# A change to a kernel

A Trainium2 kernel in raw Bass. Each change is traced through the code before it is run; then its result is given, and at the end why.

## The inputs

From the reference program:

~~~python
D_MODEL = 1024
BATCH = 1
SEQ = 1024
DEPTH = 1
HEAD_DIM = 64
FOX_HEADS = 8
DIL_GROUPS = ((128, 1), (512, 4), (2048, 16))
DIL_HEADS_PER_GROUP = 4
DIL_HEADS = DIL_HEADS_PER_GROUP * len(DIL_GROUPS)
D_FF = 4 * D_MODEL
ROPE_THETA = 500000.0
ROPE_DIM = HEAD_DIM // 4
Q_BLOCK = 128
EPS = 1e-6
NEG_INF = -1e30
FOX_W = FOX_HEADS * HEAD_DIM
DIL_W = DIL_HEADS * HEAD_DIM
DIL_OUT_W = DIL_HEADS_PER_GROUP * HEAD_DIM
IN_SPLIT_SIZES = (FOX_W, FOX_W, FOX_W, FOX_HEADS, DIL_W, DIL_W, DIL_W, D_MODEL, D_MODEL)
D_IN = sum(IN_SPLIT_SIZES)
kernel_name = 'hybrid_fox_dilated_gated_block'
_drawn_inputs = setup_inputs
def setup_inputs(seed: int = 0) -> dict:
    key = jax.random.key(seed)
    ks = jax.random.split(key, 12)
    f32 = jnp.float32
    def nrm(k, shape, fan_in):
        return jax.random.normal(k, shape, f32) * (fan_in ** -0.5)
    return {
        'x': jax.random.normal(ks[0], (BATCH, SEQ, D_MODEL), f32),
        'norm_attn_g': 1.0 + 0.02 * jax.random.normal(ks[1], (DEPTH, D_MODEL), f32),
        'w_in': nrm(ks[2], (DEPTH, D_MODEL, D_IN), D_MODEL),
        'b_forget': 2.0 + 0.5 * jax.random.normal(ks[3], (DEPTH, FOX_HEADS), f32),
        'w_branch_a': nrm(ks[4], (DEPTH, FOX_W, D_MODEL), FOX_W),
        'w_branch_b': nrm(ks[5], (DEPTH, DIL_OUT_W, D_MODEL), DIL_OUT_W),
        'w_out': nrm(ks[6], (DEPTH, D_MODEL, D_MODEL), D_MODEL),
        'norm_mlp_g': 1.0 + 0.02 * jax.random.normal(ks[7], (DEPTH, D_MODEL), f32),
        'w_up': nrm(ks[8], (DEPTH, D_MODEL, D_FF), D_MODEL),
        'w_down': nrm(ks[9], (DEPTH, D_FF, D_MODEL), D_FF),
        'norm_final_g': 1.0 + 0.02 * jax.random.normal(ks[10], (D_MODEL,), f32),
    }
def setup_inputs(seed=0):
    import zlib
    import numpy as np
    out = dict(_drawn_inputs(seed))
    spreads = {}
    factors = {'norm_attn_g': 6.822, 'norm_mlp_g': 8.932, 'norm_final_g': 8.483}
    for name, (base, spread) in spreads.items():
        noise = np.random.default_rng([zlib.crc32(name.encode()), seed]).standard_normal(out[name].shape)
        drawn = base * np.exp(spread * noise) if base else spread * noise
        out[name] = __import__('jax').numpy.asarray(drawn.astype(out[name].dtype))
    for name, factor in factors.items():
        out[name] = (out[name] * factor).astype(out[name].dtype)
    return out
~~~

## The kernel

This version passes the check below. Parts that the changes do not touch are left out, as marked.

~~~python
from contextlib import ExitStack
import concourse.bass as bass
from concourse import mybir
ALU = mybir.AluOpType
ACT = mybir.ActivationFunctionType
BF16 = mybir.dt.bfloat16
F32 = mybir.dt.float32
F32R = mybir.dt.float32r
AX_X = mybir.AxisListType.X
P = 128
D = 1024
S = 1024
KC = D // P
HD = 64
HALF = 512
EPS = 1e-6
NEG = -1e30
FOX_HEADS = 8
FOX_W = FOX_HEADS * HD
DILATIONS = (1, 4, 16)
DIL_W = 4 * HD * len(DILATIONS)
COL_FA = 3 * FOX_W
COL_QB = COL_FA + FOX_HEADS
COL_KB = COL_QB + DIL_W
COL_VB = COL_KB + DIL_W
COL_GA = COL_VB + DIL_W
COL_GB = COL_GA + D
QSCALE = float(HD) ** -0.5
FF_BLOCKS = 8
N_DIL = 2 * len(DILATIONS)
N_FOX = FOX_HEADS // 2
N_GATE = KC
CH0 = 1
CH_OUT = CH0 + 3 * (N_DIL + N_FOX + N_GATE)
PRIME = 1
STEPS = 16
MIX = N_DIL + N_FOX
GROUP_STEPS = ((0, 1, 2), (3, 4, 5), (6, 7, 8), (9, 10, 11), (12, 13), (14, 15))
GROUP_OUT = {g[-1] + 1: n for n, g in enumerate(GROUP_STEPS[:5])}
def dil_of(t):
    return DILATIONS[t // 2] if t < N_DIL else None
def column(G):
    t, s = divmod(G, STEPS)
    if t >= N_DIL:
        return G
    return (((t // 2) * 8 + s // 2) * 2 + t % 2) * 2 + s % 2
def key_tiles(t, i):
    dil = dil_of(t)
    if dil is None:
        return [(j, "causal" if j == i else None) for j in range(i + 1)]
    if dil == 16:
        return [(i, "twoblock")]
    if i % (8 // dil) == 0:
        return [(i, "causal")]
    return [(i - 1, "prev"), (i, "causal")]
def tiles_of(G):
    return key_tiles(G // STEPS, G % STEPS // 2)
def units_of(G):
    n = len(tiles_of(G))
    return [(a, min(a + 4, n)) for a in range(0, n, 4)]
def units_before(G):
    return sum(len(units_of(x)) for x in range(G))
def tile_tokens(ap, t, i):
    d = dil_of(t)
    if d in (None, 1):
        return ap[:, i * P:(i + 1) * P]
    v = ap.rearrange("p (l r) -> p r l", r=d)
    if d == 4:
        return v[:, i // 2, (i % 2) * P:(i % 2 + 1) * P]
    return v[:, 2 * i:2 * i + 2, :]
def tile_view(ap, t):
    return ap.rearrange("p (r l) -> p r l", r=2) if dil_of(t) == 16 else ap
def natural(ap, t):
    d = dil_of(t)
    return ap if d in (None, 1) else ap.rearrange("p (l r) -> p r l", r=d)
def ordered(ap, t):
    d = dil_of(t)
    return ap if d in (None, 1) else ap.rearrange("p (r l) -> p r l", r=d)
def after(eng, sem, n):
    if n > 0:
        eng.wait_ge(sem, n)
def build(nc, x, g_attn, w_in, b_forget, w_branch, w_out, g_mlp, w_up, w_down, g_final, rope, out):
# ... lines 83 to 89 left out
    with ExitStack() as ctx:
        def sb(name, shape, dt):
            return ctx.enter_context(nc.sbuf_tensor(name, shape, dt))
        def sem(name):
            return ctx.enter_context(nc.semaphore(name))
# ... lines 95 to 97 left out
        raw = sb("raw", [P, 2, 1024], F32)
        wsp = sb("wsp", [P, 2, 2, 1024], F32R)
# ... lines 100 to 119 left out
        PS = [ctx.enter_context(nc.psum_tensor(f"ps{i}", [P, 1024], F32)) for i in range(4)]
        MASK = {"causal": masks[:, 0, :], "prev": masks[:, 1, :], "twoblock": masks[:, 2, :]}
        k_st = [[work[:, (2 * b + h) * 1024:(2 * b + h + 1) * 1024] for h in range(2)] for b in range(2)]
        v_nat = work[:, 4 * 1024:6 * 1024].rearrange("p (t h s d) -> p t h s d", t=8, h=2, s=2)
# ... lines 124 to 126 left out
        k_raw, v_raw = tmp[:, 4, :], tmp[:, 5, :]
        rope_c, rope_s = tmp[:, 0, :], tmp[:, 1, :]
        psc = [PS[0], PS[1]]
        def psp(u, g):
            return (PS[0] if u <= N_DIL and g % 2 else PS[3])[:, HALF:2 * HALF]
        pso = PS[3][:, 0:HALF]
        lrow = [tmp[0:4, 0, :], tmp[0:4, 1, :], tmp[0:4, 3, :]]
        def q_raw(t):
            return tmp[:, 2 + t % 2, :]
        def probs(G):
            if G < STEPS * N_DIL:
                return tmp[:, 6, (G % 2) * 256:(G % 2 + 1) * 256]
            return tmp[:, G % 2, :]
# ... lines 140 to 144 left out
        def raw_at(n):
            return (raw[:, 1, :], raw[:, 0, :], tmp[:, 2, :], tmp[:, 4, :])[n % 4]
        def wsp_at(n, part):
            return (wsp[:, 1, part, :], wsp[:, 0, part, :], work[:, 8192 + part * 1024:9216 + part * 1024],
                    work[:, 10240 + part * 1024:11264 + part * 1024])[n % 4]
        def loaded_at(n):
            return ((w_in_s[1], 28 + n // 4), (w_in_s[0], 29 + n // 4), (w_in_s[2], 1 + n // 4),
                    (w_in_s[3], 1 + n // 4))[n % 4]
# ... lines 153 to 159 left out
        w_lo = sem("w_lo")
# ... lines 161 to 177 left out
        raw_out = sem("raw_out")
        roped = sem("roped")
        half_done = sem("half_done")
        k_hi = sem("k_hi")
        k_lo = sem("k_lo")
# ... lines 183 to 185 left out
        v_hi = sem("v_hi")
        v_lo = sem("v_lo")
# ... lines 188 to 246 left out
        def _(sp):
            def load_chunk(slot, src, dst=None):
                dst = raw[:, slot, :] if dst is None else dst
                n = src.shape[1] * src.shape[2]
                sp.dma_start(dst[:, 0:n].rearrange("p (k c) -> p k c", k=src.shape[1]), src).then_inc(w_in_s[slot], 16)
# ... lines 252 to 272 left out
            def xcol(m):
                sp.dma_start(tmp[:, 0, :].rearrange("p (t c) -> p t c", t=8),
                             x_t[:, :, bass.ds(m * P, P) if not isinstance(m, int) else slice(m * P, m * P + P)]
                             ).then_inc(xcol_in, 16)
            SLOT = (1, 0, 2, 3)
# ... lines 278 to 282 left out
            for n in range(KC):
# ... lines 284 to 286 left out
                if n + 4 < KC:
                    sp.wait_ge(w_lo, CH_OUT + n + 1)
                    load_chunk(SLOT[n % 4], w_out_v[:, :, (n + 4) * P:(n + 5) * P], raw_at(n + 4))
            with sp.Fori(0, FF_BLOCKS) as b:
                for c in range(8):
                    sp.wait_ge(w_lo, b * 8 + (CH_OUT + KC + c - 4 + 1))
                    if c < 4:
                        src = w_up_v[:, :, bass.ds(b * 512 + c * P, P)]
                    else:
                        src = w_dn_v[:, bass.ds(b * 4, 4), (c - 4) * 256:(c - 3) * 256]
                    load_chunk(SLOT[c % 4], src, raw_at(c))
            sp.wait_ge(w_lo, CH_OUT + KC + 8 * FF_BLOCKS)
            sp.dma_start(tmp[:, 2, :], g_final).then_inc(gfin_in, 16)
            for i in range(8):
# ... lines 301 to 307 left out
            def step(ins):
                n[0] += 1
                ins.then_inc(consts, 1)
            def settle():
                pool.wait_ge(consts, n[0])
# ... lines 313 to 344 left out
        N_CONST = 8 + 5 + 1 + 3 + 2
        @block.tensor
        def _(pe):
            def split_products(ps, w, mv, ks, last_inc=None):
                ins = None
                for half in range(2):
                    cols = slice(half * HALF, (half + 1) * HALF)
                    for k in range(ks):
                        for n, (wp, mp) in enumerate(((0, 0), (0, 1), (1, 0))):
                            ins = pe.matmul(ps[:, cols], w(wp, k), mv(mp, k)[:, cols],
                                            start=(k == 0 and n == 0), stop=(k == ks - 1 and n == 2))
                return ins
            def w_of(c):
                return lambda part, k: wsp[:, c % 2, part, k * P:(k + 1) * P]
            def h_at(part, k):
                return hspl[:, part, k, :]
# ... lines 361 to 372 left out
            pe.wait_ge(xlo, 16)
            pe.wait_ge(w_lo, 1)
            split_products(PS[0], w_of(0), h_at, KC).then_inc(w_used, 1)
            def project(u, g, a, b):
                c = CH0 + 3 * u + g // 2
                cols = slice((g % 2) * HALF, (g % 2 + 1) * HALF)
                if a == 0:
                    after(pe, raw_out, 6 * u + g - (1 if u <= N_DIL and g else 0))
                    pe.wait_ge(w_lo, c + 1)
                for n in range(a, b):
                    k, (wp, mp) = n // 3, ((0, 0), (0, 1), (1, 0))[n % 3]
                    ins = pe.matmul(psp(u, g), wsp[:, c % 2, wp, k * P:(k + 1) * P], hspl[:, mp, k, cols],
                                    start=(n == 0), stop=(n == 23), skip_group_check=True)
                if b == 24:
                    ins.then_inc(w_used if g % 2 else half_done, 1)
            def project_part(G, part):
                t, s = divmod(G, STEPS)
                if t + 1 < MIX:
                    g = next(n for n, steps in enumerate(GROUP_STEPS) if s in steps)
                    per = 24 // len(GROUP_STEPS[g])
                    a = (s - GROUP_STEPS[g][0]) * per
                    project(t + 1, g, a + per * part // 3, a + per * (part + 1) // 3)
            def scores(G):
                t, s = divmod(G, STEPS)
                h = s % 2
                tiles = tiles_of(G)
                if s == 0:
                    pe.wait_ge(k_lo, 2 * t + 2)
                pe.wait_ge(q_lo, 2 * G + 2)
                after(pe, exp_done, G - 1)
                ps = psc[G % 2]
                base = tiles[0][0]
                end = tiles[-1][0] + 1 - base
                for c0 in range(0, end, 4):
                    n = min(4, end - c0)
                    o = ps[:, c0 * P:(c0 + n) * P]
                    kc = slice((base + c0) * P, (base + c0 + n) * P)
                    ops = [(q_st[:, G % 3, 0, :], k_st[t % 2][h][:, kc], o),
                           (q_st[:, G % 3, 1, :], k_st[t % 2][h][:, kc], o)]
                    if t >= N_DIL:
                        ops.append((fsel[:, 2 * (t - N_DIL) + h, :], fbias[:, kc], o))
                    for j, mask in tiles:
                        if mask and c0 <= j - base < c0 + n:
# ... lines 416 to 420 left out
            def transposes(G):
                pe.wait_ge(exp_done, G + 1)
                if G % STEPS == 1:
                    pe.wait_ge(v_lo, 2 * (G // STEPS) + 2)
                for n, (a, b) in enumerate(units_of(G)):
                    u = units_before(G) + n
                    after(pe, pt_lo, u - 1)
                    for k in range(a, b):
                        ins = pe.transpose(PS[2][:, (u % 2) * HALF + (k - a) * P:(u % 2) * HALF + (k - a + 1) * P],
                                           probs(G)[:, k * P:(k + 1) * P], ident[:])
                    ins.then_inc(tr_done, 1)
            def out_transpose(i):
                pe.wait_ge(on_done, 2 * i + 2)
                pe.transpose(pso[:, 256:256 + P], o_nat[:, i % 2, :], ident[:]).then_inc(ot_done, 1)
            def values(G):
                t, s = divmod(G, STEPS)
                tiles = tiles_of(G)
                pe.wait_ge(pt_lo, units_before(G + 1))
                pe.wait_ge(v_lo, 2 * t + 2)
                after(pe, on_done, G)
                after(pe, ote_done, (G - 1) // 2)
# ... lines 442 to 448 left out
            def value_transposes(t):
                pe.wait_ge(raw_out, 6 * t + 6)
                pe.wait_ge(pt_lo, units_before(STEPS * t + 1))
                for i in range(8):
                    ins = pe.transpose(PS[2][:, i * P:(i + 1) * P], v_raw[:, i * P:(i + 1) * P], ident[:])
                    if i % 4 == 3:
                        ins.then_inc(vt_done, 1)
            def mixer_steps(first, last):
                for G in range(first, last + 4):
                    if G < last:
                        scores(G)
                    if G < last:
                        project_part(G, 0)
                    if first <= G - 1 < last:
                        transposes(G - 1)
                    if G < last:
                        project_part(G, 1)
                    if G < last:
                        project_part(G, 2)
                    if G % 2 == 0 and G - 4 >= first:
                        out_transpose((G - 4) // 2)
                    if first <= G - 2 < last:
                        values(G - 2)
                    if G % STEPS == 1 and G < last:
                        value_transposes(G // STEPS)
# ... lines 474 to 480 left out
            pe.wait_ge(ote_done, 8 * N_DIL)
            pe.wait_ge(raw_out, 6 * (N_DIL + 1))
            lse_v = rowsum[:, 0:96].rearrange("p (g i c) -> p g i c", g=3, i=8)
            for g in range(3):
# ... lines 485 to 500 left out
            mixer_steps(STEPS * N_DIL, STEPS * MIX)
            pe.wait_ge(exp_done, STEPS * MIX)
            pe.wait_ge(pt_lo, units_before(STEPS * MIX))
            pe.wait_ge(ote_done, 8 * MIX)
            with pe.Fori(0, N_GATE // 2) as it:
                for n in range(6):
                    m, j = divmod(n, 3)
                    c = CH0 + 3 * MIX + n
                    if j < 2:
                        pe.wait_ge(sig_ok, it * 4 + (2 * m + j) + PRIME)
                        pe.wait_ge(w_lo, it * 6 + (c + 1))
                        split_products(PS[j], w_of(c), h_at, KC).then_inc(w_used, 1)
                    else:
                        pe.wait_ge(br_lo, 6)
                        pe.wait_ge(gmul, it * 4 + 2 * m + PRIME)
                        pe.wait_ge(w_lo, it * 6 + (c + 1))
                        split_products(PS[2], w_of(c), lambda part, k: br_in[:, part, k, :], 4)
                        split_products(PS[3], lambda part, k, c=c: wsp[:, c % 2, part, (4 + k) * P:(5 + k) * P],
# ... lines 519 to 521 left out
            for n in range(KC):
# ... lines 523 to 527 left out
                ins.then_inc(xct_done, 1)
                pe.wait_ge(w_lo, CH_OUT + n + 1)
                if n >= 2:
                    pe.wait_ge(resid, n - 1)
# ... lines 532 to 535 left out
            def mean_square(done):
                for half in range(2):
                    cols = slice(half * HALF, (half + 1) * HALF)
                    ins = pe.matmul(PS[0][:, cols], mean_w[:], tmp[:, 3, cols], start=True, stop=True)
                ins.then_inc(done, 1)
# ... lines 541 to 543 left out
            with pe.Fori(0, FF_BLOCKS) as b:
                for j in range(4):
# ... lines 546 to 550 left out
                    else:
                        pe.wait_ge(u_r, b * 4 + (j - 1) + PRIME)
                    pe.wait_ge(w_lo, b * 8 + (CH_OUT + KC + j + 1))
                    split_products(PS[j % 2], lambda part, k: wsp_at(j, part)[:, k * P:(k + 1) * P], h_at,
                                   KC).then_inc(w_used, 1)
                for m in range(8):
                    if m % 2 == 0:
                        pe.wait_ge(w_lo, b * 8 + (CH_OUT + KC + 4 + m // 2 + 1))
                    if m < 2:
                        pe.wait_ge(dn_add, b * 8 + PRIME)
# ... lines 561 to 584 left out
        def _(act):
# ... lines 586 to 588 left out
            def link(ins):
                chain[0] += 1
                ins.then_inc(achain, 1)
                act.wait_ge(achain, chain[0])
            def split_hi(c, wait=0):
                act.wait_ge(w_in_s[c % 2], 16 * (c // 2 + 1))
                after(act, w_used, c - 1)
                act.copy(wsp[:, c % 2, 0, :], raw[:, c % 2, :]).then_inc(w_hi, 1)
            for half in range(2):
                for i in range(4):
# ... lines 599 to 616 left out
            act.wait_ge(consts, N_CONST)
            act.copy(spread[:], spread_f[:]).then_inc(spread_ok, 1)
            act.wait_ge(fz_ok, 1)
            fz, fe = tmp[0:FOX_HEADS, 0, :], tmp[0:FOX_HEADS, 1, :]
# ... lines 621 to 624 left out
            def group_wait(u, g):
                if g % 2:
                    act.wait_ge(w_used, CH0 + 3 * u + g // 2 + 1)
                else:
                    act.wait_ge(half_done, 3 * u + g // 2 + 1)
            def raw_evacuate(u, g):
                group_wait(u, g)
                if g == 0:
                    after(act, k_lo, 2 * u)
                elif g == 2:
                    after(act, q_lo, 2 * STEPS * (u - 1))
                    act.wait_ge(fbias_ok, 1)
                elif g == 4:
                    after(act, vt_done, 2 * u)
                    if u < N_DIL:
                        act.wait_ge(roped, 8 * u + 8)
                half = g % 2
                if g < 4:
                    dst = (k_raw if g < 2 else q_raw(u))[:, half * HALF:(half + 1) * HALF]
                    src = psp(u, g)
                else:
                    d = dil_of(u) or 1
                    n = HALF // d
                    dst = v_raw.rearrange("p (r l) -> p r l", r=d)[:, :, half * n:(half + 1) * n]
                    src = psp(u, g).rearrange("p (l r) -> p r l", r=d)
                act.copy(dst, src).then_inc(raw_out, 1)
            def k_stack(u):
                act.wait_ge(raw_out, 6 * u + 2)
                if u < N_DIL:
                    act.wait_ge(roped, 8 * u + 4)
                after(act, qk_done, STEPS * (u - 1))
                for h, row in ((0, 0), (1, 64)):
                    act.copy(ordered(k_st[u % 2][h][row:row + 64], u), natural(k_raw[row:row + 64], u)).then_inc(k_hi, 1)
            def q_tile(G):
                t, s = divmod(G, STEPS)
                act.wait_ge(raw_out, 6 * t + 4)
                if t < N_DIL:
                    act.wait_ge(roped, 8 * t + 8)
                after(act, qk_done, G - 2)
                row = 64 * (s % 2)
                for dst in (0, 64):
                    act.activation(tile_view(q_st[dst:dst + 64, G % 3, 0, :], t),
                                   tile_tokens(q_raw(t)[row:row + 64], t, s // 2), ACT.Copy,
                                   scale=QSCALE).then_inc(q_hi, 1)
            def values_hi(t):
                for bank in range(2):
                    act.wait_ge(vt_done, 2 * t + bank + 1)
                    after(act, pv_done, STEPS * t)
                    act.copy(v_nat[:, 4 * bank:4 * bank + 4, :, 0, :],
                             PS[2][:, bank * HALF:(bank + 1) * HALF].rearrange("p (t h d) -> p t h d", t=4, h=2)
                             ).then_inc(v_hi, 1)
            def exps(G):
                n = len(tiles_of(G))
                c = column(G)
                act.wait_ge(max_done, G + 1)
                after(act, tr_done, units_before(G - 1))
                act.activation(probs(G)[:, 0:n * P], psc[G % 2][:, 0:n * P], ACT.Exp,
                               bias=negmax[:, c:c + 1], accum_out=rowsum[:, c:c + 1]).then_inc(exp_done, 1)
            def probs_hi(G):
                for n, (a, b) in enumerate(units_of(G)):
                    u = units_before(G) + n
                    act.wait_ge(tr_done, u + 1)
                    after(act, pv_done, G - 1)
                    act.copy(pt[:, G % 2, 0, a * P:b * P],
                             PS[2][:, (u % 2) * HALF:(u % 2) * HALF + (b - a) * P]).then_inc(pt_hi, 1)
            def out_part(G):
                c = column(G)
                act.wait_ge(pv_done, G + 1)
                act.wait_ge(inv_done, G + 1)
                after(act, on_done, G - 1)
                act.activation(o_part[:, G % 2, :], pso[:, (G % 2) * P + HD:(G % 2 + 1) * P], ACT.Copy,
                               scale=rowinv[:, c:c + 1]).then_inc(op_done, 1)
            def out_store(i):
                act.wait_ge(ot_done, i + 1)
                act.wait_ge(pv_done, min(2 * i + 3, STEPS * (N_DIL if i < 8 * N_DIL else MIX)))
                t, tile = divmod(i, 8)
                if t < N_DIL:
                    dst = tile_tokens(og[:, t // 2, (t % 2) * 1024:(t % 2 + 1) * 1024], t, tile)
                else:
                    dst = keep[:, (t - N_DIL) * 1024 + tile * P:(t - N_DIL) * 1024 + (tile + 1) * P]
                act.copy(dst, tile_view(pso[:, 256:256 + P], t)).then_inc(ote_done, 1)
            def mixer_steps(first, last):
                for G in range(first, last + 4):
                    t, s = divmod(G, STEPS)
                    if s in GROUP_OUT and G < last and t + 1 < MIX:
                        raw_evacuate(t + 1, GROUP_OUT[s])
                    if s == 0 and G > first and t < MIX:
                        raw_evacuate(t, 5)
                    if G % 2 and G - 5 >= first:
                        out_store((G - 5) // 2)
                    if first <= G - 3 < last:
                        out_part(G - 3)
                    if G < last and G + 2 < STEPS * MIX:
                        q_tile(G + 2)
                    if G < last:
                        exps(G)
                    if first <= G - 1 < last:
                        probs_hi(G - 1)
                    if G < last:
                        if s == 1:
                            values_hi(t)
                        if s == 2:
                            split_hi(CH0 + 3 * t + 4)
                        if t + 1 < MIX:
                            if s == 7:
                                split_hi(CH0 + 3 * t + 5)
                            if s == 10:
                                k_stack(t + 1)
                            if s == 13:
                                split_hi(CH0 + 3 * t + 6)
            raw_evacuate(0, 0)
            raw_evacuate(0, 1)
            split_hi(3)
            k_stack(0)
            raw_evacuate(0, 2)
            raw_evacuate(0, 3)
            split_hi(4)
            q_tile(0)
            q_tile(1)
            raw_evacuate(0, 4)
            raw_evacuate(0, 5)
            mixer_steps(0, STEPS * N_DIL)
            act.wait_ge(exp_done, STEPS * N_DIL)
            act.wait_ge(inv_done, STEPS * N_DIL)
            act.activation(rowsum[:, 0:96], rowsum[:, 0:96], ACT.Ln).then_inc(ln_ok, 1)
            act.wait_ge(lsub_ok, 1)
            for g in range(3):
                act.activation(lrow[g], lrow[g], ACT.Exp).then_inc(lexp_ok, 1)
            act.wait_ge(alpha_f, 1)
            act.wait_ge(alpha0, 1)
            for g in range(3):
                act.copy(alpha_st[0:4, g, :], lrow[g]).then_inc(alpha_hi, 1)
            act.wait_ge(comb_ok, 1)
            mixer_steps(STEPS * N_DIL, STEPS * MIX)
            act.wait_ge(pv_done, STEPS * MIX)
            act.wait_ge(ote_done, 8 * MIX)
            for k in range(6):
                src = keep[:, k * 1024:(k + 1) * 1024] if k < 4 else ob[:, (k - 4) * 1024:(k - 3) * 1024]
                act.copy(br_in[:, 0, k, :], src).then_inc(br_hi, 1)
            with act.Fori(0, N_GATE // 2) as it:
                for n in range(6):
# ... lines 766 to 772 left out
                    act.wait_ge(w_used, it * 6 + (c + 1))
                    act.copy(wsp[:, c % 2, 0, :], raw[:, c % 2, :]).then_inc(w_hi, 1)
            act.wait_ge(w_used, CH_OUT)
            for c in range(KC):
                act.wait_ge(mixed_ok, N_GATE + PRIME)
                act.copy(hspl[:, 0, c, :], kp[:, c, :]).then_inc(m_hi, 1)
            def split_hi2(n, b=None):
                loaded, count = loaded_at(n)
                if b is None:
                    act.wait_ge(loaded, 16 * count)
                    act.wait_ge(w_used, CH_OUT + max(n - 3, 0))
                else:
                    act.wait_ge(loaded, b * 32 + 16 * count)
                    act.wait_ge(w_used, b * 8 + (CH_OUT + n - 3))
                act.copy(wsp_at(n, 0), raw_at(n)).then_inc(w_hi, 1)
            split_hi2(2)
            for n in range(KC):
                split_hi2(n + 3)
                act.wait_ge(xct_done, n + 1)
                if n == 0:
                    act.wait_ge(m_lo, KC)
                act.copy(kp[:, n, :], PS[2 + n % 2][:]).then_inc(xres, 1)
                act.wait_ge(resid, n + 1)
                if n >= 1:
# ... lines 797 to 804 left out
            def mlp_block(b, last):
                for j in range(4):
# ... lines 807 to 812 left out
                    act.wait_ge(w_used, b * 8 + (CH_OUT + KC))
                    act.copy(hid[:, 0, j, :], tmp[:, 1, :]).then_inc(u_hi, 1)
                for j in range(4, 8):
                    if not last or j + 3 < 8:
# ... lines 817 to 824 left out
                            act.activation(tmp[:, 0, :], kp[:, m, :], ACT.Square).then_inc(fsq, 1)
            with act.Fori(0, FF_BLOCKS - 1) as b:
                mlp_block(b, False)
            mlp_block(FF_BLOCKS - 1, True)
            act.wait_ge(fmean_out, 1)
            act.activation(xstat[:], xstat[:], ACT.Sqrt).then_inc(froot, 1)
        @block.vector
        def _(dve):
            for primed in (gmul, mixed_ok, u_r, u_lo, dn_add):
                dve.sem_inc(primed, 1)
            chain = [0]
            def link(ins):
                chain[0] += 1
                ins.then_inc(dchain, 1)
                dve.wait_ge(dchain, chain[0])
            def split_lo(c):
                dve.wait_ge(w_hi, c + 1)
                dve.tensor_tensor(wsp[:, c % 2, 1, :], raw[:, c % 2, :], wsp[:, c % 2, 0, :].bitcast(F32),
                                  ALU.subtract).then_inc(w_lo, 1)
            for half in range(2):
                h4 = slice(4 * half, 4 * half + 4)
                dve.wait_ge(x_sq, 4 * half + 4)
                dve.tensor_scalar(xstat[:, h4], xstat[:, h4], 1.0 / D, EPS, ALU.mult, ALU.add).then_inc(x_st, 1)
                dve.wait_ge(x_root, half + 1)
                dve.reciprocal(xrstd[:, h4], xstat[:, h4]).then_inc(x_rs, 1)
                dve.wait_ge(x_rs, half + 1)
                for i in range(4):
                    t = 4 * half + i
                    dve.tensor_scalar(tmp[:, i, :], tmp[:, i, :], xrstd[:, t:t + 1], None, ALU.mult).then_inc(x_scaled, 1)
                if half == 0:
                    split_lo(0)
                else:
                    split_lo(1)
                for c in range(KC):
# ... lines 859 to 862 left out
                    dve.scalar_tensor_tensor(out=hspl[:, 1, c, cols], in0=bank, scalar=ga_g[:, c:c + 1],
                                             in1=hspl[:, 0, c, cols].bitcast(F32), op0=ALU.mult,
                                             op1=ALU.subtract).then_inc(xlo, 1)
            H8 = FOX_HEADS
            fz, fe, fc, fo = (tmp[0:H8, i, :] for i in range(4))
# ... lines 868 to 870 left out
            dve.wait_ge(small_in, 48)
            dve.tensor_scalar(fz, PS[0][0:H8, :], bfor[0:H8, :], None, ALU.add).then_inc(fz_ok, 1)
            link(dve.memset(fo, 1.0))
            dve.wait_ge(fln_ok, 1)
            dve.wait_ge(fz_ok, 1)
            link(dve.scalar_tensor_tensor(out=fz, in0=fz, scalar=0.0, in1=fe, op0=ALU.min, op1=ALU.subtract))
            link(dve.tensor_tensor_scan(fc, fo, fz, 0.0, ALU.mult, ALU.add))
            dve.wait_ge(consts, N_CONST)
            link(dve.tensor_scalar(fbias[0:H8, :], fc, -1.0, None, ALU.mult))
            link(dve.scalar_tensor_tensor(out=fz, in0=fc, scalar=-1.0, in1=fbias[0:H8, :], op0=ALU.mult,
                                          op1=ALU.subtract))
            link(dve.tensor_copy(mid, fz))
            dve.tensor_copy(fbias[32:32 + H8, :], fz)
            link(dve.tensor_tensor(fz, fz, mid, ALU.subtract))
            dve.tensor_copy(fbias[64:64 + H8, :], fz).then_inc(fbias_ok, 1)
            split_lo(2)
            dve.wait_ge(fbias_ok, 1)
            def rotate(u, which, n):
                x = (k_raw, q_raw(u))[which]
                if n == 0:
                    dve.wait_ge(raw_out, 6 * u + 2 * which + 2)
                    dve.wait_ge(rope_in, 16)
                    after(dve, vt_done, 2 * u)
                    swap = list(range(8, 16)) + list(range(8)) + list(range(16, 32))
                    ins = dve.stream_shuffle(v_raw, x, swap)
                else:
                    dve.wait_ge(roped, 8 * u + 4 * which + n)
                    if n == 1:
                        ins = dve.tensor_tensor(x, x, rope_c, ALU.mult)
                    elif n == 2:
                        ins = dve.tensor_tensor(v_raw, v_raw, rope_s, ALU.mult)
                    else:
                        ins = dve.tensor_tensor(x, x, v_raw, ALU.add)
                ins.then_inc(roped, 1)
            def k_stack(u, h):
                row = 64 * h
                dve.wait_ge(k_hi, 2 * u + h + 1)
                dve.tensor_tensor(ordered(k_st[u % 2][h][64 - row:P - row], u), natural(k_raw[row:row + 64], u),
                                  ordered(k_st[u % 2][h][row:row + 64].bitcast(F32), u), ALU.subtract).then_inc(k_lo, 1)
            def q_tile(G):
                t, s = divmod(G, STEPS)
                row = 64 * (s % 2)
                dve.wait_ge(q_hi, 2 * G + 2)
                for dst in (0, 64):
                    dve.scalar_tensor_tensor(out=tile_view(q_st[dst:dst + 64, G % 3, 1, :], t),
                                             in0=tile_tokens(q_raw(t)[row:row + 64], t, s // 2), scalar=QSCALE,
                                             in1=tile_view(q_st[row:row + 64, G % 3, 0, :].bitcast(F32), t),
                                             op0=ALU.mult, op1=ALU.subtract).then_inc(q_lo, 1)
            def values_lo(t):
                for bank in range(2):
                    dve.wait_ge(v_hi, 2 * t + bank + 1)
                    dve.tensor_tensor(v_nat[:, 4 * bank:4 * bank + 4, :, 1, :],
                                      PS[2][:, bank * HALF:(bank + 1) * HALF].rearrange("p (t h d) -> p t h d", t=4, h=2),
                                      v_nat[:, 4 * bank:4 * bank + 4, :, 0, :].bitcast(F32),
                                      ALU.subtract).then_inc(v_lo, 1)
            def maxes(G):
                n = len(tiles_of(G))
                c = column(G)
                dve.wait_ge(qk_done, G + 1)
                dve.tensor_reduce(negmax[:, c:c + 1], psc[G % 2][:, 0:n * P], AX_X, ALU.max,
                                  negate=True).then_inc(max_done, 1)
            def probs_lo(G):
                for n, (a, b) in enumerate(units_of(G)):
                    u = units_before(G) + n
                    dve.wait_ge(pt_hi, u + 1)
                    dve.tensor_tensor(pt[:, G % 2, 1, a * P:b * P],
                                      PS[2][:, (u % 2) * HALF:(u % 2) * HALF + (b - a) * P],
                                      pt[:, G % 2, 0, a * P:b * P].bitcast(F32), ALU.subtract).then_inc(pt_lo, 1)
            def inverses(G):
                c = column(G)
                dve.wait_ge(exp_done, G + 1)
                dve.reciprocal(rowinv[:, c:c + 1], rowsum[:, c:c + 1]).then_inc(inv_done, 1)
            def outs(G):
                i, h = divmod(G, 2)
                c = column(G)
                dve.wait_ge(op_done, G + 1)
                dve.wait_ge(inv_done, G + 1)
                after(dve, ot_done, i - 1)
                dve.scalar_tensor_tensor(out=o_nat[:, i % 2, h * HD:(h + 1) * HD],
                                         in0=pso[:, h * P:h * P + HD], scalar=rowinv[:, c:c + 1],
                                         in1=o_part[:, h, :], op0=ALU.mult, op1=ALU.add).then_inc(on_done, 1)
            def mixer_steps(first, last):
                for G in range(first, last + 3):
                    t, s = divmod(G, STEPS)
                    if first <= G - 3 < last:
                        outs(G - 3)
                    if G < last:
                        maxes(G)
                    if first <= G - 1 < last:
                        probs_lo(G - 1)
                        inverses(G - 1)
                    if G < last and G + 2 < STEPS * MIX:
                        q_tile(G + 2)
                    if G < last:
                        if s == 1:
                            values_lo(t)
                        if s == 2:
                            split_lo(CH0 + 3 * t + 4)
                        if t + 1 < MIX:
                            if s == 7:
                                split_lo(CH0 + 3 * t + 5)
                            if s in (10, 11):
                                k_stack(t + 1, s - 10)
                            if s == 13:
                                split_lo(CH0 + 3 * t + 6)
                            if t + 1 < N_DIL:
                                if 6 <= s < 10:
                                    rotate(t + 1, 0, s - 6)
                                if s in (12, 13):
                                    rotate(t + 1, 1, 2 * (s - 12))
                                    rotate(t + 1, 1, 2 * (s - 12) + 1)
            for n in range(4):
                rotate(0, 0, n)
            split_lo(3)
            k_stack(0, 0)
            k_stack(0, 1)
            for n in range(4):
                rotate(0, 1, n)
            split_lo(4)
            q_tile(0)
            q_tile(1)
            mixer_steps(0, STEPS * N_DIL)
            dve.wait_ge(ln_ok, 1)
            dve.tensor_tensor(rowsum[:, 0:96], rowsum[:, 0:96], negmax[:, 0:96], ALU.subtract).then_inc(lse_ok, 1)
            for g, dil in enumerate(DILATIONS):
                dve.wait_ge(lt_done, g + 1)
                dst, src = lrow[g], PS[2 + g % 2][0:4, :]
                if dil > 1:
                    dst = dst.rearrange("p (l r) -> p r l", r=dil)
                    src = src.rearrange("p (r l) -> p r l", r=dil)
                dve.tensor_copy(dst, src).then_inc(lt_out, 1)
            dve.wait_ge(lt_out, 3)
            top = tmp[0:4, 6, :]
# ... lines 1004 to 1016 left out
            for g in range(3):
                dve.wait_ge(alpha_hi, g + 1)
                dve.tensor_tensor(alpha_st[32:36, g, :], lrow[g], alpha_st[0:4, g, :].bitcast(F32),
                                  ALU.subtract).then_inc(alpha_ok, 1)
            dve.wait_ge(ote_done, 8 * N_DIL)
            for n in range(6):
# ... lines 1023 to 1025 left out
                one = dst if g == 0 else tmp[:, 6, :]
                dve.tensor_tensor(one, PS[n % 2][:], og[:, g, pair * 1024:(pair + 1) * 1024], ALU.mult).then_inc(spr_out, 1)
                dve.wait_ge(spr_out, n + 1)
                if g > 0:
# ... lines 1030 to 1035 left out
            for k in range(6):
                src = keep[:, k * 1024:(k + 1) * 1024] if k < 4 else ob[:, (k - 4) * 1024:(k - 3) * 1024]
                dve.wait_ge(br_hi, k + 1)
                dve.tensor_tensor(br_in[:, 1, k, :], src, br_in[:, 0, k, :].bitcast(F32), ALU.subtract).then_inc(br_lo, 1)
            with dve.Fori(0, N_GATE // 2) as it:
                for n in range(6):
                    m, j = divmod(n, 3)
                    c = CH0 + 3 * MIX + n
                    if j == 2:
                        dve.wait_ge(w_used, it * 6 + (c + 1))
                        for a in range(2):
                            dve.wait_ge(sig_ok, it * 4 + (2 * m + a + 1) + PRIME)
                            dve.tensor_tensor(tmp[:, a, :], tmp[:, a, :], PS[2 + a][:], ALU.mult).then_inc(gmul, 1)
                        dve.wait_ge(gmul, it * 4 + (2 * m + 2) + PRIME)
                        dve.tensor_tensor(keep[:, bass.ds(it * 2048 + m * 1024, 1024)], tmp[:, 0, :], tmp[:, 1, :],
                                          ALU.add).then_inc(mixed_ok, 1)
                    dve.wait_ge(w_hi, it * 6 + (c + 3))
                    dve.tensor_tensor(wsp[:, c % 2, 1, :], raw[:, c % 2, :], wsp[:, c % 2, 0, :].bitcast(F32),
                                      ALU.subtract).then_inc(w_lo, 1)
            dve.wait_ge(mixed_ok, N_GATE + PRIME)
            for c in range(KC):
                dve.wait_ge(m_hi, c + 1)
                dve.tensor_tensor(hspl[:, 1, c, :], kp[:, c, :], hspl[:, 0, c, :].bitcast(F32), ALU.subtract).then_inc(m_lo, 1)
            def split_lo2(n, b=0):
                dve.wait_ge(w_hi, b * 8 + (CH_OUT + n + 1))
                dve.tensor_tensor(wsp_at(n, 1), raw_at(n), wsp_at(n, 0).bitcast(F32), ALU.subtract).then_inc(w_lo, 1)
            dve.memset(tmp[:, 3, :], 0.0).then_inc(acc_ok, 1)
            split_lo2(2)
            for n in range(KC):
                split_lo2(n + 3)
                dve.wait_ge(w_used, CH_OUT + n + 1)
                dve.wait_ge(xres, n + 1)
                dve.tensor_tensor(kp[:, n, :], kp[:, n, :], PS[n % 2][:], ALU.add).then_inc(resid, 1)
                dve.wait_ge(sq_ok, n + 1)
                dve.wait_ge(acc_ok, n + 1)
                dve.tensor_tensor(tmp[:, 3, :], tmp[:, 3, :], tmp[:, 1, :], ALU.add).then_inc(acc_ok, 1)
            for c in range(KC):
                dve.wait_ge(h_hi, c + 1)
                dve.scalar_tensor_tensor(out=hspl[:, 1, c, :], in0=kp[:, c, :], scalar=gm_g[:, c:c + 1],
                                         in1=hspl[:, 0, c, :].bitcast(F32), op0=ALU.mult,
                                         op1=ALU.subtract).then_inc(h_lo, 1)
            dve.wait_ge(mean_out, 1)
            dve.reciprocal(tmp[:, 3, :], tmp[:, 1, :]).then_inc(rstd_ok, 1)
            dve.wait_ge(rstd_ok, 1)
            def mlp_block(b, last):
                for j in range(4):
# ... lines 1082 to 1084 left out
                    dve.scalar_tensor_tensor(out=tmp[:, 0, :], in0=PS[j % 2][:], scalar=0.0, in1=tmp[:, 3, :],
                                             op0=ALU.max, op1=ALU.mult).then_inc(u_r, 1)
                    dve.wait_ge(u_hi, b * 4 + (j + 1))
                    dve.tensor_tensor(hid[:, 1, j, :], tmp[:, 1, :], hid[:, 0, j, :].bitcast(F32),
                                      ALU.subtract).then_inc(u_lo, 1)
                if last:
                    link(dve.memset(tmp[:, 3, :], 0.0))
                for j in range(4, 8):
                    if not last or j + 3 < 8:
                        split_lo2(KC + j + 3, b)
                    for m in (2 * j - 8, 2 * j - 7):
                        if m % 2:
                            dve.wait_ge(w_used, b * 8 + (CH_OUT + KC + 4 + m // 2 + 1))
                        else:
                            dve.wait_ge(dn_even, b * 4 + (m // 2 + 1))
                        dve.tensor_tensor(kp[:, m, :], kp[:, m, :], PS[2 + m % 2][:], ALU.add).then_inc(dn_add, 1)
                        if last:
                            dve.wait_ge(fsq, m + 1)
# ... lines 1103 to 1120 left out
def kernel(**inputs):
# ... lines 1122 to 1125 left out
    half = HD // 8
# ... lines 1127 to 1149 left out
    args = [nc.dram_tensor(f"in_{k}", a.shape, mybir.dt.from_np(a.dtype), kind="ExternalInput").ap()
            for k, a in arrays.items()]
    out = nc.dram_tensor("out_y", (S, D), F32, kind="ExternalOutput").ap()
# ... lines 1153 to 1156 left out
~~~

## The check

Each version is built for the chip and then run in the instruction-level simulator with its race detector on. The run must end, and the outputs must be finite and agree with the reference within bounds. A version can fail by a data race, a semaphore race, a deadlock, NaN or inf, wrong values, a read of memory that it has not written, or a refusal by the build. The simulator fills memory that was never written with NaN and refuses most reads of bytes that still belong to an earlier tile.

## Change 1, to the kernel above

~~~diff
--- before.py
+++ after.py
@@ -36,6 +36,8 @@
 STEPS = 16
 MIX = N_DIL + N_FOX
 GROUP_STEPS = ((0, 1, 2), (3, 4, 5), (6, 7, 8), (9, 10, 11), (12, 13), (14, 15))
+ROTATE_OPS = {3: (0,), 4: (1,), 5: (2, 3), 6: (4, 5), 7: (6, 7), 9: (8,), 10: (9,), 11: (10, 11),
+              12: (12, 13), 13: (14, 15)}
 GROUP_OUT = {g[-1] + 1: n for n, g in enumerate(GROUP_STEPS[:5])}
 def dil_of(t):
     return DILATIONS[t // 2] if t < N_DIL else None
@@ -396,8 +398,8 @@
                 t, s = divmod(G, STEPS)
                 h = s % 2
                 tiles = tiles_of(G)
-                if s == 0:
-                    pe.wait_ge(k_lo, 2 * t + 2)
+                if s < 2:
+                    pe.wait_ge(k_lo, 2 * t + s + 1)
                 pe.wait_ge(q_lo, 2 * G + 2)
                 after(pe, exp_done, G - 1)
                 ps = psc[G % 2]
@@ -637,7 +639,7 @@
                 elif g == 4:
                     after(act, vt_done, 2 * u)
                     if u < N_DIL:
-                        act.wait_ge(roped, 8 * u + 8)
+                        act.wait_ge(roped, 16 * u + 16)
                 half = g % 2
                 if g < 4:
                     dst = (k_raw if g < 2 else q_raw(u))[:, half * HALF:(half + 1) * HALF]
@@ -648,18 +650,18 @@
                     dst = v_raw.rearrange("p (r l) -> p r l", r=d)[:, :, half * n:(half + 1) * n]
                     src = psp(u, g).rearrange("p (l r) -> p r l", r=d)
                 act.copy(dst, src).then_inc(raw_out, 1)
-            def k_stack(u):
+            def k_stack(u, h):
                 act.wait_ge(raw_out, 6 * u + 2)
                 if u < N_DIL:
-                    act.wait_ge(roped, 8 * u + 4)
+                    act.wait_ge(roped, 16 * u + 8)
                 after(act, qk_done, STEPS * (u - 1))
-                for h, row in ((0, 0), (1, 64)):
-                    act.copy(ordered(k_st[u % 2][h][row:row + 64], u), natural(k_raw[row:row + 64], u)).then_inc(k_hi, 1)
+                row = 64 * h
+                act.copy(ordered(k_st[u % 2][h][row:row + 64], u), natural(k_raw[row:row + 64], u)).then_inc(k_hi, 1)
             def q_tile(G):
                 t, s = divmod(G, STEPS)
                 act.wait_ge(raw_out, 6 * t + 4)
                 if t < N_DIL:
-                    act.wait_ge(roped, 8 * t + 8)
+                    act.wait_ge(roped, 16 * t + 16)
                 after(act, qk_done, G - 2)
                 row = 64 * (s % 2)
                 for dst in (0, 64):
@@ -728,14 +730,15 @@
                         if t + 1 < MIX:
                             if s == 7:
                                 split_hi(CH0 + 3 * t + 5)
-                            if s == 10:
-                                k_stack(t + 1)
+                            if s in (8, 9):
+                                k_stack(t + 1, s - 8)
                             if s == 13:
                                 split_hi(CH0 + 3 * t + 6)
             raw_evacuate(0, 0)
             raw_evacuate(0, 1)
             split_hi(3)
-            k_stack(0)
+            k_stack(0, 0)
+            k_stack(0, 1)
             raw_evacuate(0, 2)
             raw_evacuate(0, 3)
             split_hi(4)
@@ -837,10 +840,13 @@
                 chain[0] += 1
                 ins.then_inc(dchain, 1)
                 dve.wait_ge(dchain, chain[0])
-            def split_lo(c):
+            def split_lo(c, half=None):
+                cols = slice(0, 1024) if half is None else slice(half * HALF, (half + 1) * HALF)
                 dve.wait_ge(w_hi, c + 1)
-                dve.tensor_tensor(wsp[:, c % 2, 1, :], raw[:, c % 2, :], wsp[:, c % 2, 0, :].bitcast(F32),
-                                  ALU.subtract).then_inc(w_lo, 1)
+                ins = dve.tensor_tensor(wsp[:, c % 2, 1, cols], raw[:, c % 2, cols],
+                                        wsp[:, c % 2, 0, cols].bitcast(F32), ALU.subtract)
+                if half != 0:
+                    ins.then_inc(w_lo, 1)
             for half in range(2):
                 h4 = slice(4 * half, 4 * half + 4)
                 dve.wait_ge(x_sq, 4 * half + 4)
@@ -885,22 +891,24 @@
             dve.tensor_copy(fbias[64:64 + H8, :], fz).then_inc(fbias_ok, 1)
             split_lo(2)
             dve.wait_ge(fbias_ok, 1)
-            def rotate(u, which, n):
-                x = (k_raw, q_raw(u))[which]
+            def rotate(u, which, half, n):
+                cols = slice(half * HALF, (half + 1) * HALF)
+                x = (k_raw, q_raw(u))[which][:, cols]
+                other = v_raw[:, cols]
                 if n == 0:
-                    dve.wait_ge(raw_out, 6 * u + 2 * which + 2)
+                    dve.wait_ge(raw_out, 6 * u + 2 * which + half + 1)
                     dve.wait_ge(rope_in, 16)
                     after(dve, vt_done, 2 * u)
                     swap = list(range(8, 16)) + list(range(8)) + list(range(16, 32))
-                    ins = dve.stream_shuffle(v_raw, x, swap)
+                    ins = dve.stream_shuffle(other, x, swap)
                 else:
-                    dve.wait_ge(roped, 8 * u + 4 * which + n)
+                    dve.wait_ge(roped, 16 * u + 8 * which + 4 * half + n)
                     if n == 1:
-                        ins = dve.tensor_tensor(x, x, rope_c, ALU.mult)
+                        ins = dve.tensor_tensor(x, x, rope_c[:, cols], ALU.mult)
                     elif n == 2:
-                        ins = dve.tensor_tensor(v_raw, v_raw, rope_s, ALU.mult)
+                        ins = dve.tensor_tensor(other, other, rope_s[:, cols], ALU.mult)
                     else:
-                        ins = dve.tensor_tensor(x, x, v_raw, ALU.add)
+                        ins = dve.tensor_tensor(x, x, other, ALU.add)
                 ins.then_inc(roped, 1)
             def k_stack(u, h):
                 row = 64 * h
@@ -916,13 +924,12 @@
                                              in0=tile_tokens(q_raw(t)[row:row + 64], t, s // 2), scalar=QSCALE,
                                              in1=tile_view(q_st[row:row + 64, G % 3, 0, :].bitcast(F32), t),
                                              op0=ALU.mult, op1=ALU.subtract).then_inc(q_lo, 1)
-            def values_lo(t):
-                for bank in range(2):
-                    dve.wait_ge(v_hi, 2 * t + bank + 1)
-                    dve.tensor_tensor(v_nat[:, 4 * bank:4 * bank + 4, :, 1, :],
-                                      PS[2][:, bank * HALF:(bank + 1) * HALF].rearrange("p (t h d) -> p t h d", t=4, h=2),
-                                      v_nat[:, 4 * bank:4 * bank + 4, :, 0, :].bitcast(F32),
-                                      ALU.subtract).then_inc(v_lo, 1)
+            def values_lo(t, bank):
+                dve.wait_ge(v_hi, 2 * t + bank + 1)
+                dve.tensor_tensor(v_nat[:, 4 * bank:4 * bank + 4, :, 1, :],
+                                  PS[2][:, bank * HALF:(bank + 1) * HALF].rearrange("p (t h d) -> p t h d", t=4, h=2),
+                                  v_nat[:, 4 * bank:4 * bank + 4, :, 0, :].bitcast(F32),
+                                  ALU.subtract).then_inc(v_lo, 1)
             def maxes(G):
                 n = len(tiles_of(G))
                 c = column(G)
@@ -949,43 +956,45 @@
                 dve.scalar_tensor_tensor(out=o_nat[:, i % 2, h * HD:(h + 1) * HD],
                                          in0=pso[:, h * P:h * P + HD], scalar=rowinv[:, c:c + 1],
                                          in1=o_part[:, h, :], op0=ALU.mult, op1=ALU.add).then_inc(on_done, 1)
+            def side_work(G):
+                t, s = divmod(G, STEPS)
+                u = t + 1
+                jobs = []
+                if s == 1:
+                    jobs += [lambda: values_lo(t, 0), lambda: values_lo(t, 1)]
+                for s0, s1, c in ((3, 4, 3 * t + 4), (8, 10, 3 * t + 5), (14, 14, 3 * t + 6)):
+                    if u < MIX or s0 == 3:
+                        jobs += [lambda c=c: split_lo(CH0 + c, 0)] if s == s0 else []
+                        jobs += [lambda c=c: split_lo(CH0 + c, 1)] if s == s1 else []
+                if u < MIX and s in (9, 15):
+                    jobs.append(lambda: k_stack(u, (s - 9) // 6))
+                if u < N_DIL:
+                    jobs += [lambda n=n: rotate(u, n // 8, n // 4 % 2, n % 4) for n in ROTATE_OPS.get(s, ())]
+                return jobs
             def mixer_steps(first, last):
                 for G in range(first, last + 3):
                     t, s = divmod(G, STEPS)
                     if first <= G - 3 < last:
                         outs(G - 3)
+                    jobs = side_work(G) if G < last else []
                     if G < last:
                         maxes(G)
+                    for job in jobs[:1]:
+                        job()
                     if first <= G - 1 < last:
                         probs_lo(G - 1)
                         inverses(G - 1)
                     if G < last and G + 2 < STEPS * MIX:
                         q_tile(G + 2)
-                    if G < last:
-                        if s == 1:
-                            values_lo(t)
-                        if s == 2:
-                            split_lo(CH0 + 3 * t + 4)
-                        if t + 1 < MIX:
-                            if s == 7:
-                                split_lo(CH0 + 3 * t + 5)
-                            if s in (10, 11):
-                                k_stack(t + 1, s - 10)
-                            if s == 13:
-                                split_lo(CH0 + 3 * t + 6)
-                            if t + 1 < N_DIL:
-                                if 6 <= s < 10:
-                                    rotate(t + 1, 0, s - 6)
-                                if s in (12, 13):
-                                    rotate(t + 1, 1, 2 * (s - 12))
-                                    rotate(t + 1, 1, 2 * (s - 12) + 1)
-            for n in range(4):
-                rotate(0, 0, n)
+                    for job in jobs[1:]:
+                        job()
+            for n in range(8):
+                rotate(0, 0, n // 4, n % 4)
             split_lo(3)
             k_stack(0, 0)
             k_stack(0, 1)
-            for n in range(4):
-                rotate(0, 1, n)
+            for n in range(8):
+                rotate(0, 1, n // 4, n % 4)
             split_lo(4)
             q_tile(0)
             q_tile(1)
~~~

### Trace

1. The diff, hunk by hunk.
   - `ROTATE_OPS`: assigns sixteen rotation operations per `u` to steps 3 to 13 of a block.
   - `scores`: the wait on `k_lo` is split over s = 0 and s = 1 (buffer `k_st`).
   - `raw_evacuate`: the `roped` threshold becomes `16 * u + 16` (buffer `v_raw`).
   - ACT `k_stack` and `q_tile`: `k_stack` takes one head per call, `roped` thresholds 16u+8 and 16t+16, semaphore `k_hi`.
   - ACT `mixer_steps` and prologue: `k_stack` moves from s = 10 to s = 8 and 9.
   - `split_lo`: optional column halves of `wsp` and `raw`; `w_lo` is incremented only with the second half.
   - `rotate`: halves of `k_raw`, `q_raw`, `v_raw`, `rope_c`, `rope_s`; semaphores `raw_out`, `roped`, `vt_done`.
   - `values_lo`: one bank of PS[2] per call; semaphores `v_hi`, `v_lo`.
   - `side_work` and DVE `mixer_steps`: the first job of a step runs between `maxes(G)` and `probs_lo(G - 1)`, the rest after `q_tile(G + 2)`.
   - DVE prologue: eight rotations per operand instead of four.

2. `roped` counts. Operation k = 8·which + 4·half + n of unit u starts with 16u + k increments before it. Its wait for n > 0 is `16 * u + 8 * which + 4 * half + n`, which is 16u + k. For u = 0, which = 1, half = 1, n = 3 that is 15, and the last increment gives 16. `raw_evacuate(0, 4)` waits 16, `k_stack(0, h)` waits 8, `q_tile(0)` waits 16. For u = 5 the last value is 96 = 16·5 + 16. All increments come from DVE in queue order, so no other increment can satisfy a wait early. The counts agree.

3. Is `v_raw` overwritten between the k rotation and the q rotation? The halves use disjoint columns. In the loop, q half 0 (operation 8) is issued at s = 9 after job `k_stack(u, 0)`, which waits `k_hi` ≥ 2u+1, and ACT increments that only after `roped` ≥ 16u+8. In the prologue `k_stack(0, 0)` also stands between. That wait orders the earlier add before the new shuffle, so the reuse closes.

4. Do rotations meet their inputs? Operation 0 at s = 3 needs `raw_out` 6u+1, from ACT `raw_evacuate(u, 0)` at s = 3 (`GROUP_OUT` gives 3:0, 6:1, 9:2, 12:3, 14:4). Operation 4 at s = 6 needs 6u+2, operation 8 at s = 9 needs 6u+3, operation 12 at s = 12 needs 6u+4. Each evacuation heads ACT's step and depends on PE's projection of the step before. PE's step G-1 reaches that projection after `transposes(G - 2)`, whose `pt_lo` demand lies at or before `probs_lo(G - 3)`, issued in DVE step G-2. The early position of the job is harmless there.

5. The `split_lo` halves. At t = 0 chunk 5 has halves at s = 3 and 4, chunk 6 at s = 8 and 10, chunk 7 both at s = 14. ACT issues the high parts at s = 2, 7, 13, each before the DVE step. PE needs chunk 5 from s = 6, chunk 6 from s = 12, chunk 7 from the next s = 0. `w_lo` comes with the second half; the Trainium skill's PSUM page calls the VectorE queue strict FIFO, though its VectorE page says this gives no same-engine read-after-write safety. Neither half reads the other's output. The unsemaphored first half relies on in-order completion, as does `dve.tensor_copy(fbias[32:32 + H8, :], fz)` ahead of `fbias_ok`; the skill does not state completion order for VectorE in so many words, so a small doubt is left here.

6. `k_stack`. ACT writes head 0 at s = 8, after `roped` 16u+8, supplied by operations 6 and 7 at DVE s = 7. Head 1 comes at s = 9. DVE takes head 0 at s = 9 and head 1 at s = 15. PE `scores` waits `k_lo` ≥ 2t+1 for s = 0 (head 0) and 2t+2 for s = 1 (head 1), matching `h = s % 2`; the operands index `k_st[t % 2][h]`. `raw_evacuate(u, 0)` still waits `k_lo` ≥ 2u before overwriting `k_raw`. The operands close.

7. The job at s = 1. `side_work` gives for s == 1 `jobs += [lambda: values_lo(t, 0), lambda: values_lo(t, 1)]`; no split or rotation belongs to s = 1, so `jobs[:1]` is `values_lo(t, 0)`. DVE order at G = 1 (t = 0) is therefore: `maxes(1)`, `values_lo(0, 0)`, then `probs_lo(0)`. Previously `probs_lo(0)` came first. Question: does `v_hi` depend on `probs_lo(0)`?
   - `values_lo(0, 0)` executes `dve.wait_ge(v_hi, 2 * t + bank + 1)`, that is `v_hi` ≥ 1.
   - `v_hi` is incremented in ACT `values_hi(0)` at s = 1, behind `act.wait_ge(vt_done, 2 * t + bank + 1)`, that is `vt_done` ≥ 1.
   - `vt_done` is incremented in PE `value_transposes(0)`, called at the end of PE's G = 1, behind `pe.wait_ge(pt_lo, units_before(STEPS * t + 1))`.
   - `units_before(1)` sums x = 0 only: `key_tiles(0, 0)` with dilation 1 gives `[(0, "causal")]`, so one unit. PE needs `pt_lo` ≥ 1.
   - `pt_lo` reaches 1 only through `probs_lo(0)`, which increments it once per unit. DVE issues that after `values_lo(0, 0)`.

   The cycle is DVE `v_hi` → ACT `vt_done` → PE `pt_lo` → DVE. Nothing shortens it.

8. Could a prior increment release the cycle? The primed semaphores are `gmul, mixed_ok, u_r, u_lo, dn_add` on DVE and `sig_ok, u_sq` on ACT; `pt_lo`, `v_hi` and `vt_done` are not among them. G = 1 is the first block, so there is no surplus: `probs_lo` has not run at G = 0, because `first <= G - 1` is false there. The PE wait guards PS[2] columns 0 to 511, which hold the transposed probabilities of G = 0 until `probs_lo(0)` reads them, so it is a real dependence on the step just postponed. The wait does not vary with timing.

9. Is the cycle reached? DVE prologue: `rotate` for k, `split_lo(3)`, `k_stack`, `rotate` for q, `split_lo(4)`, `q_tile(0)`, `q_tile(1)`, each fed by the ACT prologue in the same order. At G = 0, `maxes(0)` needs `qk_done` 1 and `q_tile(2)` needs `q_hi` 6; nothing in s = 0 adds a job. At G = 1 `maxes(1)` needs scores(1), which needs `k_lo` ≥ 2 and `q_lo` ≥ 4, both already produced. DVE thus arrives at the `v_hi` wait and stays. Part of `scores` is left out, but its printed waits suffice.

10. Other places. At s = 9, 14 and 15 the first job waits on ACT's earlier steps (s = 8, 13, 9), so those do not close a cycle. The lambdas bind `n=n` and `c=c`, and `t`, `u`, `s` are local to one call, so no late binding error appears. The half-width operands stay in SBUF on the same partitions.

11. Weighing: the `s == 1` job placed ahead of `probs_lo(G - 1)` closes a three-engine wait cycle in the first block, on every schedule. The in-order reliance of step 5 comes after it and is only possible. No wrong value or bad read is met earlier. Forecast: the run stops at G = 1 with DVE waiting on `v_hi`, ACT on `vt_done` and PE on `pt_lo`.

Verdict before the run: it deadlocks (chance of passing: 2 in 100).

### Result

The version deadlocked.

~~~text
DeadlockException: Deadlock detected!
simulate(): machine quiescent with 35 timeline(s) still parked — deadlock:
  core 0 I-10613: parked on SemWait { wait: SyncWait { sync_type: semaphore, id: 139, ant_name: Some("v_hi"), wait_mode: sem_ge_imm, wait_value: Some(1), wait_reg: None }, receive_overhead_ns: 7 }
  core 0 I-352: parked on SemWait { wait: SyncWait { sync_type: semaphore, id: 148, ant_name: Some("pv_done"), wait_mode: sem_ge_imm, wait_value: Some(96), wait_reg: None }, receive_overhead_ns: 35 }
  core 0 I-671: parked on SemWait { wait: SyncWait { sync_type: semaphore, id: 147, ant_name: Some("pt_lo"), wait_mode: sem_ge_imm, wait_value: Some(1), wait_reg: None }, receive_overhead_ns: 29 }
[cut]
~~~

## Trying a fix

Step 7 found this fault: the parked `v_hi` wait for 1 is `values_lo(0, 0)`, and the `pt_lo` wait for 1 is `value_transposes(0)`. The message is cut before any `vt_done` line. The `pv_done` wait for 96 likely is a bystander on left-out code. The repair keeps early jobs except at s = 1.

~~~diff
--- before.py
+++ after.py
@@ -980,5 +980,6 @@
                     if G < last:
                         maxes(G)
-                    for job in jobs[:1]:
+                    early = 0 if s == 1 else 1
+                    for job in jobs[:early]:
                         job()
                     if first <= G - 1 < last:
@@ -987,5 +988,5 @@
                     if G < last and G + 2 < STEPS * MIX:
                         q_tile(G + 2)
-                    for job in jobs[1:]:
+                    for job in jobs[early:]:
                         job()
             for n in range(8):
~~~

At s = 1 both `values_lo` calls now follow `probs_lo(G - 1)`, so PE gets its `pt_lo` count and `v_hi` can rise. Each other early job waits only on work fed by earlier DVE steps. No count or buffer changes. The deadlock hid the rest of the run: the first `split_lo` half has no increment of its own and relies on in-order completion, as the printed `fbias` copy does. That leaves a modest risk. Chance of passing: 88 in 100.

The patched version passed the check.

The pass confirms that moving both `values_lo` calls behind `probs_lo(G - 1)` at s == 1 removes the deadlock, and that no further fault which this check catches was hidden behind it; the patched version was not run on a chip. It cures the fault and gives up one thing: the early place of `values_lo(t, 0)` in each block. That the `pv_done` wait was a bystander was a guess at left-out lines.

## Why change 1 failed

The deciding rule is that an in-order queue cannot pass its own parked wait, so an increment queued behind that wait cannot help to release it. The original kernel had the same waits in `values_lo` and in PE, but its DVE order, with `values_lo(t)` after `probs_lo(G - 1)`, protected them.

The Trainium skill's hang page names an unsatisfiable set of semaphore waits as a cause of hangs, so a chip would hang too (not run).

The trace in hindsight. Steps 7 and 8 decided it, and step 9's path to G = 1 fits as well.

One detail is false. Step 8 says "PS[2] columns 0 to 511, which hold the transposed probabilities of G = 0". G = 0 has one tile, so they fill columns 0 to 127. The value transposes write over those columns too, so the dependence is real.

Step 5 left a doubt about the first half of `split_lo`, which carries no increment. The patched version keeps that form and passes, so the simulator accepts it; on a chip it is not run. The early rotations of step 4 and the first jobs of step 10 also stay in the patched version. Step 9 leans on left-out lines: the increment of `qk_done`, on which `maxes` waits, is not printed, and the step says that part of `scores` is left out.

To carry over. When a change moves work earlier in one engine's in-order stream, follow each moved wait through the other engines back to its source, and check that no link needs an increment that the same engine now issues later, starting with the first trip, where no earlier increment gives slack.
